# Start-up of the indexer: PSUM bank choice for the index-query tiles, order of the first RMS root and first index queries, and the pool engine's first key split

A Trainium2 kernel in raw Bass, reviewed for correctness before it was run.

## The reference

~~~python
import functools
import jax, jax.numpy as jnp
from jax import lax
import numpy as np
D_MODEL = 2048
BATCH = 1
SEQ = 256
DEPTH = 1
DEC_BATCH = 8
DEC_SEQ = 1
PAST_LEN = 1024
PAGE_SIZE = 128
N_META = 16
N_HEADS = 8
N_KV_HEADS = 2
HEAD_DIM = 128
ATTN_WIDTH = N_HEADS * HEAD_DIM
KV_WIDTH = N_KV_HEADS * HEAD_DIM
N_IDX_HEADS = 16
IDX_DIM = 64
TOPK_MAX = 256
POOL_WINDOWS = (2, 4, 8, 16)
POOL_WIDTH = D_MODEL - ATTN_WIDTH
POOL_GROUP = POOL_WIDTH // len(POOL_WINDOWS)
POOL_BUF = max(POOL_WINDOWS) - 1
MIX_WIDTH = ATTN_WIDTH + POOL_WIDTH
D_FF = 5632
CONV_WIDTH = 3
Q_BLOCK = 128
RMS_EPS = 1e-6
Q_END = ATTN_WIDTH
K_END = Q_END + KV_WIDTH
V_END = K_END + KV_WIDTH
IQ_END = V_END + N_IDX_HEADS * IDX_DIM
IK_END = IQ_END + IDX_DIM
IW_END = IK_END + N_IDX_HEADS
IN_COLS = IW_END + POOL_WIDTH
IN_OFFSETS = (Q_END, K_END, V_END, IQ_END, IK_END, IW_END)
kernel_name = "hymba_dsa_pool_convffn_step"
def _rmsnorm(x, g):
    xf = x.astype(jnp.float32)
    y = xf * lax.rsqrt(jnp.mean(xf * xf, axis=-1, keepdims=True) + RMS_EPS)
    return (y * g.astype(jnp.float32)).astype(x.dtype)
def _index_scores(iq, iw, ik):
    s = jnp.einsum('bqhd,bsd->bqsh', iq, ik).astype(jnp.float32) * (IDX_DIM ** -0.5)
    w = iw.astype(jnp.float32) * (N_IDX_HEADS ** -0.5)
    return jnp.einsum('bqsh,bqh->bqs', jax.nn.relu(s), w)
def _select_keys(scores, qpos, kpos, topk):
    admissible = kpos[None, None, :] <= qpos[None, :, None]
    scores = jnp.where(admissible, scores, -jnp.inf)
    _, idx = lax.top_k(scores, topk)
    valid = idx <= qpos[None, :, None]
    return idx, valid
def _attend_selected(q, k_sel, v_sel, valid):
    B, Q = q.shape[:2]
    qg = q.reshape(B, Q, N_KV_HEADS, N_HEADS // N_KV_HEADS, HEAD_DIM)
    s = jnp.einsum('bqgrd,bqkgd->bqgrk', qg, k_sel).astype(jnp.float32) * (HEAD_DIM ** -0.5)
    s = jnp.where(valid[:, :, None, None, :], s, -jnp.inf)
    p = jax.nn.softmax(s, axis=-1)
    o = jnp.einsum('bqgrk,bqkgd->bqgrd', p.astype(v_sel.dtype), v_sel)
    return o.reshape(B, Q, N_HEADS, HEAD_DIM)
def _to_blocks(a, n_blk):
    pad = n_blk * Q_BLOCK - a.shape[1]
    a = jnp.pad(a, [(0, 0), (0, pad)] + [(0, 0)] * (a.ndim - 2))
    return jnp.moveaxis(a.reshape((a.shape[0], n_blk, Q_BLOCK) + a.shape[2:]), 1, 0)
def _sparse_attn_prompt(q, k, v, iq, ik, iw, topk):
    B, T = q.shape[:2]
    n_blk = -(-T // Q_BLOCK)
    kpos = jnp.arange(T)
    gather = jax.vmap(lambda rows, ii: rows[ii])
    def block(args):
        qb, iqb, iwb, blk = args
        qpos = blk * Q_BLOCK + jnp.arange(Q_BLOCK)
        idx, valid = _select_keys(_index_scores(iqb, iwb, ik), qpos, kpos, topk)
        return _attend_selected(qb, gather(k, idx), gather(v, idx), valid)
    out = lax.map(block, (_to_blocks(q, n_blk), _to_blocks(iq, n_blk),
                          _to_blocks(iw, n_blk), jnp.arange(n_blk)))
    out = jnp.moveaxis(out, 0, 1).reshape(B, n_blk * Q_BLOCK, N_HEADS, HEAD_DIM)
    return out[:, :T]
def _sparse_attn_sample(q, k_new, v_new, iq, ik_new, iw, cache_k_l, cache_v_l, cache_kidx_l, page_table, topk):
    DB, DS = q.shape[:2]
    past = page_table.shape[1] * PAGE_SIZE
    ik_past = cache_kidx_l[page_table].reshape(DB, past, IDX_DIM)
    ik_all = jnp.concatenate([ik_past, ik_new.astype(ik_past.dtype)], axis=1)
    qpos = past + jnp.arange(DS)
    kpos = jnp.arange(past + DS)
    idx, valid = _select_keys(_index_scores(iq, iw, ik_all), qpos, kpos, topk)
    pidx = jnp.minimum(idx, past - 1)
    phys = jax.vmap(lambda pt, ii: pt[ii])(page_table, pidx // PAGE_SIZE)
    slot = pidx % PAGE_SIZE
    nidx = jnp.clip(idx - past, 0, DS - 1)
    gather = jax.vmap(lambda rows, ii: rows[ii])
    is_new = (idx >= past)[..., None, None]
    k_sel = jnp.where(is_new, gather(k_new, nidx), cache_k_l[phys, slot].astype(k_new.dtype))
    v_sel = jnp.where(is_new, gather(v_new, nidx), cache_v_l[phys, slot].astype(v_new.dtype))
    return _attend_selected(q, k_sel, v_sel, valid)
def _pool_mixer(u, buf, pos0, pool_w, pool_scale):
    T = u.shape[1]
    hp = jnp.concatenate([buf.astype(u.dtype), u], axis=1)
    upf = hp.astype(jnp.float32)
    csum = jnp.concatenate([jnp.zeros_like(upf[:, :1]), jnp.cumsum(upf, axis=1)], axis=1)
    pos = pos0 + jnp.arange(T)
    outs = []
    for g, w in enumerate(POOL_WINDOWS):
        cg = csum[..., g * POOL_GROUP:(g + 1) * POOL_GROUP]
        wsum = cg[:, POOL_BUF + 1:] - cg[:, POOL_BUF + 1 - w:POOL_BUF + 1 - w + T]
        cnt = jnp.minimum(pos + 1, w).astype(jnp.float32)[None, :, None]
        ug = upf[:, POOL_BUF:, g * POOL_GROUP:(g + 1) * POOL_GROUP]
        d = (wsum / cnt - ug).astype(u.dtype)
        outs.append(jnp.einsum('btc,cd->btd', d, pool_w[g]))
    y = jnp.concatenate(outs, axis=-1) * pool_scale
    return y, hp[:, -POOL_BUF:]
def _conv_ffn(x, buf, w_up, conv_w, conv_b, w_down):
    T = x.shape[1]
    h = jnp.einsum('btd,df->btf', x, w_up)
    hp = jnp.concatenate([buf.astype(h.dtype), h], axis=1)
    c = conv_b + conv_w[0] * hp[:, 0:T]
    for i in range(1, CONV_WIDTH):
        c = c + conv_w[i] * hp[:, i:i + T]
    gate, val = jnp.split(c, 2, axis=-1)
    y = jnp.einsum('btf,fd->btd', jax.nn.silu(gate) * val, w_down)
    return y, hp[:, -(CONV_WIDTH - 1):]
def _layer(x, attn_fn, pool_buf, conv_buf, pos0, w_in, w_o, pool_w, pool_scale,
           g_mix_pre, g_mix_post, g_ffn_pre, g_ffn_post, w_up, conv_w, conv_b, w_down):
    B, T, _ = x.shape
    h = _rmsnorm(x, g_mix_pre)
    proj = jnp.einsum('btd,dc->btc', h, w_in)
    q, k, v, iq, ik, iw, u = jnp.split(proj, IN_OFFSETS, axis=-1)
    q = q.reshape(B, T, N_HEADS, HEAD_DIM)
    k = k.reshape(B, T, N_KV_HEADS, HEAD_DIM)
    v = v.reshape(B, T, N_KV_HEADS, HEAD_DIM)
    iq = iq.reshape(B, T, N_IDX_HEADS, IDX_DIM)
    a = attn_fn(q, k, v, iq, ik, iw).reshape(B, T, ATTN_WIDTH)
    p, new_pool = _pool_mixer(u, pool_buf, pos0, pool_w, pool_scale)
    mix = jnp.concatenate([a, p.astype(a.dtype)], axis=-1)
    x = x + _rmsnorm(jnp.einsum('btm,md->btd', mix, w_o), g_mix_post)
    f, new_conv = _conv_ffn(_rmsnorm(x, g_ffn_pre), conv_buf, w_up, conv_w, conv_b, w_down)
    x = x + _rmsnorm(f, g_ffn_post)
    return x, k, v, ik, new_pool, new_conv
def setup_inputs(seed: int = 0) -> dict:
    key = jax.random.key(seed)
    ks = jax.random.split(key, 24)
    f32 = jnp.float32
    n_pages = PAST_LEN // PAGE_SIZE
    n_used = DEC_BATCH * n_pages
    n_pool = n_used + max(1, n_used // 4)
    nrm = lambda k, shape, s: jax.random.normal(k, shape, f32) * s
    page_table = jax.random.permutation(ks[0], n_pool)[:n_used].reshape(DEC_BATCH, n_pages).astype(jnp.int32)
    return {
        "x_prompt": nrm(ks[1], (BATCH, SEQ, D_MODEL), 1.0),
        "x_sample": nrm(ks[2], (DEC_BATCH, DEC_SEQ, D_MODEL), 1.0),
        "cache_k": nrm(ks[3], (DEPTH, n_pool, PAGE_SIZE, N_KV_HEADS, HEAD_DIM), 1.0),
        "cache_v": nrm(ks[4], (DEPTH, n_pool, PAGE_SIZE, N_KV_HEADS, HEAD_DIM), 1.0),
        "cache_kidx": nrm(ks[5], (DEPTH, n_pool, PAGE_SIZE, IDX_DIM), 1.0),
        "state_pool": nrm(ks[6], (DEPTH, DEC_BATCH, POOL_BUF, POOL_WIDTH), 1.0),
        "state_conv": nrm(ks[7], (DEPTH, DEC_BATCH, CONV_WIDTH - 1, 2 * D_FF), 1.0),
        "page_table": page_table,
        "meta_tokens": nrm(ks[8], (N_META, D_MODEL), 1.0),
        "w_in": nrm(ks[9], (DEPTH, D_MODEL, IN_COLS), D_MODEL ** -0.5),
        "w_o": nrm(ks[10], (DEPTH, MIX_WIDTH, D_MODEL), MIX_WIDTH ** -0.5),
        "pool_w": nrm(ks[11], (DEPTH, len(POOL_WINDOWS), POOL_GROUP, POOL_GROUP), POOL_GROUP ** -0.5),
        "pool_scale": 1.0 + nrm(ks[12], (DEPTH, POOL_WIDTH), 0.1),
        "g_mix_pre": 1.0 + nrm(ks[13], (DEPTH, D_MODEL), 0.02),
        "g_mix_post": 1.0 + nrm(ks[14], (DEPTH, D_MODEL), 0.02),
        "g_ffn_pre": 1.0 + nrm(ks[15], (DEPTH, D_MODEL), 0.02),
        "g_ffn_post": 1.0 + nrm(ks[16], (DEPTH, D_MODEL), 0.02),
        "w_up": nrm(ks[17], (DEPTH, D_MODEL, 2 * D_FF), D_MODEL ** -0.5),
        "conv_w": nrm(ks[18], (DEPTH, CONV_WIDTH, 2 * D_FF), CONV_WIDTH ** -0.5),
        "conv_b": nrm(ks[19], (DEPTH, 2 * D_FF), 0.01),
        "w_down": nrm(ks[20], (DEPTH, D_FF, D_MODEL), D_FF ** -0.5),
    }
def reference(x_prompt, x_sample, cache_k, cache_v, cache_kidx, state_pool, state_conv, page_table,
              meta_tokens, w_in, w_o, pool_w, pool_scale, g_mix_pre, g_mix_post, g_ffn_pre, g_ffn_post,
              w_up, conv_w, conv_b, w_down):
    B = x_prompt.shape[0]
    DS = x_sample.shape[1]
    meta = jnp.broadcast_to(meta_tokens[None].astype(x_prompt.dtype), (B, N_META, D_MODEL))
    xp = jnp.concatenate([meta, x_prompt], axis=1)
    xs = x_sample
    T_p = xp.shape[1]
    past = page_table.shape[1] * PAGE_SIZE
    topk_p = min(TOPK_MAX, T_p // 4)
    topk_s = min(TOPK_MAX, (past + DS) // 4)
    pool_buf0 = jnp.zeros((B, POOL_BUF, POOL_WIDTH), x_prompt.dtype)
    conv_buf0 = jnp.zeros((B, CONV_WIDTH - 1, 2 * D_FF), x_prompt.dtype)
    kp, vp, ikp, poolp, convp = [], [], [], [], []
    ks_, vs_, iks_, pools_, convs_ = [], [], [], [], []
    for l in range(DEPTH):
        wl = (w_in[l], w_o[l], pool_w[l], pool_scale[l], g_mix_pre[l], g_mix_post[l],
              g_ffn_pre[l], g_ffn_post[l], w_up[l], conv_w[l], conv_b[l], w_down[l])
        attn_p = functools.partial(_sparse_attn_prompt, topk=topk_p)
        xp, k1, v1, ik1, pl1, cv1 = _layer(xp, attn_p, pool_buf0, conv_buf0, 0, *wl)
        attn_s = functools.partial(_sparse_attn_sample, cache_k_l=cache_k[l], cache_v_l=cache_v[l],
                                   cache_kidx_l=cache_kidx[l], page_table=page_table, topk=topk_s)
        xs, k2, v2, ik2, pl2, cv2 = _layer(xs, attn_s, state_pool[l], state_conv[l], past, *wl)
        kp.append(k1); vp.append(v1); ikp.append(ik1); poolp.append(pl1); convp.append(cv1)
        ks_.append(k2); vs_.append(v2); iks_.append(ik2); pools_.append(pl2); convs_.append(cv2)
    y_prompt = xp[:, N_META:]
    y_sample = xs
    return (y_prompt, y_sample,
            jnp.stack(kp), jnp.stack(vp), jnp.stack(ikp), jnp.stack(poolp), jnp.stack(convp),
            jnp.stack(ks_), jnp.stack(vs_), jnp.stack(iks_), jnp.stack(pools_), jnp.stack(convs_))
_drawn_inputs = setup_inputs
def setup_inputs(seed=0):
    import zlib
    import numpy as np
    out = dict(_drawn_inputs(seed))
    spreads = {}
    factors = {'g_mix_post': 3.373, 'g_ffn_pre': 2.814, 'g_ffn_post': 4.982, 'conv_b': 6.811}
    for name, (base, spread) in spreads.items():
        noise = np.random.default_rng([zlib.crc32(name.encode()), seed]).standard_normal(out[name].shape)
        drawn = base * np.exp(spread * noise) if base else spread * noise
        out[name] = __import__('jax').numpy.asarray(drawn.astype(out[name].dtype))
    for name, factor in factors.items():
        out[name] = (out[name] * factor).astype(out[name].dtype)
    return out
~~~

## The kernel before

This version passed the check below.

Parts that the change does not touch are left out, as marked.

~~~python
from contextlib import ExitStack
import concourse.bass as bass
from concourse import mybir
import numpy as np
F32 = mybir.dt.float32
F32R = mybir.dt.float32r
I32 = mybir.dt.int32
U32 = mybir.dt.uint32
ALU = mybir.AluOpType
ACT = mybir.ActivationFunctionType
AX = mybir.AxisListType
P = 128
D_MODEL, SEQ, DB, PAST, PAGE = 2048, 256, 8, 1024, 128
N_META, HEADS, KV, HD = 16, 8, 2, 128
IDX_HEADS, IDX_DIM = 16, 64
POOL_WIDTH, POOL_BUF, D_FF = 1024, 15, 5632
TOPK_MAX, EPS = 256, 1e-6
WINDOWS = (2, 4, 8, 16)
TP = N_META + SEQ
T = TP + DB
CONV = 3
L = N_META - (CONV - 1)
TU = T - L
TG = T - N_META
KM = D_MODEL // P
PAGES = PAST // PAGE
CTX = PAST + 1
TOPK_P = min(TOPK_MAX, TP // 4)
TOPK_S = min(TOPK_MAX, CTX // 4)
FT = D_FF // P
IKW = IDX_DIM + IDX_HEADS
PAIRS = DB // 2
QT = [(L, 128, 128), (128, 128, 256), (256, 16, 272)]
READ = [128 - L, 128, 16]
SENT = -(-TOPK_P // 8) * 8 - TOPK_P
S_AT = [0, 128 + SENT, 384 + 2 * SENT]
S_W = 656 + 3 * SENT
A_AT = [0, 128, 384]
NEG = -3e38
BIG = 3e38
MASKED = -1e30
RING = 4
CW = 8 * P
C_IK = 0
C_IQ = C_IK + 2
C_PROJ = C_IQ + 16
C_WOP = C_PROJ + 40
C_WOA = C_WOP + 16
C_UP = C_WOA + 16
C_DOWN = C_UP + 4 * FT
DOWN_CUT = [0, 8, 16, 23, 30, 37, 44]
T_IK, T_IQ = 0, 1
T_PROJ = T_IQ + 8
T_WOP = T_PROJ + 20
T_WOA = T_WOP + 16
T_UP = T_WOA + 16
T_DOWN = T_UP + 2 * FT
Y_PARTS = [(0, 2), (2, 5), (5, 8), (8, 11)]
Y_POOL = [(11, 13), (13, 16)]
X_PARTS = [0, 2, 4, 8, 12, 16]
KEEP = 24
EARLY = 8
U0, K0, V0, Q0 = 0, 8, 10, 12
G1, G2, G3, G4, PSC = 0, 16, 32, 48, 64
CWT, CBT = 72, 72 + 3 * 2 * FT
PAR_W = CBT + 2 * FT
IDN, ONE, HREP, BLK, EXP8, M64, INV, DIX, EPC, M16 = 0, 128, 256, 384, 392, 456, 464, 528, 529, 530
CON_W = 546
def shape_constants():
# ... lines 70 to 84 left out
    for (q0, nq, nk), at in zip(QT, S_AT):
        for q in range(P):
            s[q, at:at + min(q0 + q + 1, nk)] = 0.0
        s[:, at + nk:at + nk + SENT] = BIG
    return c, s
class Steps:
    def __init__(self, eng, sem):
# ... lines 92 to 100 left out
def build_program(nc, a):
    ctx = ExitStack()
    def sem(name):
        return ctx.enter_context(nc.semaphore(name))
    def sb(name, shape, dt=F32, at=None):
        return (at or ctx).enter_context(nc.sbuf_tensor(name, shape, dt))
# ... lines 107 to 161 left out
    S = sb("S", [P, S_W], at=at_1)
    W = sb("W", [P, S_W], at=at_1)
# ... lines 164 to 167 left out
    U = mixed[:, 0:8 * (POOL_BUF + T)].rearrange("p (j t) -> p j t", j=8)
    UW = POOL_BUF + TP
# ... lines 170 to 172 left out
    def v_slot(b):
        return kring[:, b % 2] if b % 4 < 2 else vring[:, b % 2]
    x1 = mixed[:, :].rearrange("p (k t) -> p k t", k=KM)
    iq = short[0:IDX_DIM, 0:4 * T].rearrange("p (h t) -> p h t", h=4)
# ... lines 177 to 186 left out
    outs = outs_rows[0:HEADS, :].rearrange("h (b e) -> h b e", b=DB)
    probsT = short[:, 3204:3204 + 512].rearrange("p (g c) -> p g c", g=PAGES)
    x0 = part
    partf = part[:, :, :].rearrange("p k t -> p (k t)")
    poolw = partf[:, 0:2048].rearrange("p (g k d) -> p g k d", g=4, k=2)
    poolst = partf[:, 2048:2048 + 960].rearrange("p (j b s) -> p j b s", j=8, b=DB)
    end_1 = at_1
    end_1.close()
    at_2 = ExitStack()
    g_hi = sb("g_hi", [P, FT, TG], F32R, at_2)
    g_lo = sb("g_lo", [P, FT, TG], F32R, at_2)
    cst = sb("cst", [P, 2, 2 * FT, DB], at=at_2)
    up = sb("up", [P, 2, 2, TU], at=at_2)
    act = sb("act", [P, 2, TG], at=at_2)
    uplast = sb("uplast", [P, 2 * FT, 2 + DB], at=at_2)
    at_2.close()
    at_h.close()
    at_3 = ExitStack()
    x2 = sb("x2", [P, KM, TG], at=at_3)
    o2 = sb("o2", [P, KM, TG], at=at_3)
    at_3.close()
    bank = [ctx.enter_context(nc.psum_tensor(f"bank{i}", [P, 512], F32)) for i in range(8)]
    misc = bank[7]
    def out_by_head(g):
        return bank[4][:, 0:P].rearrange("p (b g h) -> p g h b", b=DB, g=KV)[:, g, 4 * g:4 * g + 4, :]
    kscr = nc.dram_tensor("kscr", [DB * PAGES, P, KV * PAGE], F32).ap()
    vscr = nc.dram_tensor("vscr", [DB * PAGES, P, KV * HD], F32).ap()
    xscr = nc.dram_tensor("xscr", [P, KM, TG], F32).ap()
    raw_loaded = [sem(f"raw_loaded{i}") for i in range(RING)]
    hi_ready = sem("hi_ready")
    lo_pool = sem("lo_pool")
    lo_dve = sem("lo_dve")
    chunk_used = sem("chunk_used")
    tile_freed = sem("tile_freed")
    x_loaded = [sem(f"x_loaded{i}") for i in range(len(X_PARTS) - 1)]
    par_loaded = sem("par_loaded")
    conv_par_loaded = sem("conv_par_loaded")
    con_loaded = sem("con_loaded")
    s_loaded = sem("s_loaded")
    pt_loaded = sem("pt_loaded")
    poolw_loaded = sem("poolw_loaded")
    kix_ready = sem("kix_ready")
    kidx_loaded = sem("kidx_loaded")
    scr_loaded = sem("scr_loaded")
    k_loaded = [sem(f"k_loaded{i}") for i in range(2)]
    v_loaded = [sem(f"v_loaded{i}") for i in range(4)]
    x1_loaded = sem("x1_loaded")
# ... lines 234 to 251 left out
    iwq_done = sem("iwq_done")
    iq_ready = sem("iq_ready")
    iq_used = sem("iq_used")
    relu_ready = sem("relu_ready")
# ... lines 256 to 281 left out
    k_lo_dve = sem("k_lo_dve")
    k_lo_pool = sem("k_lo_pool")
    q_hi_ready = sem("q_hi_ready")
    q_lo_ready = sem("q_lo_ready")
# ... lines 286 to 318 left out
    def lo_wait(eng, r, cj):
# ... lines 320 to 325 left out
        elif (cj - C_UP) % 2 == 0:
            eng.wait_ge(lo_pool, 2 * r + EARLY + C_UP - C_PROJ + (cj - C_UP) // 2 + 1)
        else:
            eng.wait_ge(lo_dve, 2 * r + C_PROJ - EARLY + (cj - C_UP + 1) // 2)
    def hi_chunk(act_eng, r, cj, width=CW):
# ... lines 331 to 342 left out
    def key_pages(c):
        return slice(PAGES // 2 * c, PAGES // 2 * (c + 1))
    def key_low(eng, ops, done, b, c):
        eng.wait_ge(k_hi_ready, 2 * b + c + 1)
        if b:
# ... lines 348 to 351 left out
    def scale_rms(ops, k0, k1):
        by_token = rms[:, N_META:].unsqueeze(1).broadcast_to([P, k1 - k0, TG])
        return ops.tensor_tensor(o2[:, k0:k1, :], o2[:, k0:k1, :], by_token, ALU.mult)
    def down_width(cj):
        i = (cj - C_DOWN) % 6
        return (DOWN_CUT[i + 1] - DOWN_CUT[i]) * P
    with nc.Block() as block:
        def load_x(eng, n):
# ... lines 360 to 362 left out
        def _(sp):
            def load(r, cj, src, width=CW):
                if not isinstance(r, int):
                    lo_wait(sp, r - 1, cj) if cj >= C_UP else lo_wait(sp, r, cj - RING)
                elif 4 * r + cj >= RING:
                    lo_wait(sp, 0, 4 * r + cj - RING)
                sp.dma_start(raw[:, cj % RING, 0:width], src).then_inc(raw_loaded[cj % RING], 16)
            for n in range(5):
                if n % 2 == 0:
                    load_x(sp, n)
                else:
                    j = n // 2
                    load(0, C_IK + j, a["w_ik"][:, j * 8 * IKW:(j + 1) * 8 * IKW], 8 * IKW)
# ... lines 376 to 403 left out
            def load_k(b):
                if b >= 2:
                    sp.wait_ge(k_lo_dve, b - 1)
                    sp.wait_ge(k_lo_pool, b - 1)
                sp.dma_start(kring[:, b % 2], kv_src[0][b]).then_inc(k_loaded[b % 2], 16)
            def load_v(b):
                if b < 2:
                    sp.wait_ge(k_lo_dve, DB - 1 + b)
                    sp.wait_ge(k_lo_pool, DB - 1 + b)
                if b in (2, 3):
                    sp.wait_ge(kq_used, 2 * DB)
                if b >= 4:
                    sp.wait_ge(spv_done if b % 2 else vq_used, b // 2 - 1)
                sp.dma_start(v_slot(b), kv_src[1][b]).then_inc(v_loaded[b % 4], 16)
            def load_wo(n):
# ... lines 419 to 478 left out
            sp.wait_ge(copied, 32)
        @block.gpsimd
        def _(pool):
            nc.gpsimd.memset(idle[:, :], 0.0).then_inc(idle_ready, 1)
            nc.gpsimd.memset(iqbd, 0.0).then_inc(zeroed, 1)
            nc.gpsimd.memset(qbd[:, :], 0.0).then_inc(zeroed, 1)
            nc.gpsimd.memset(qnew[:, :], 0.0).then_inc(zeroed, 1)
            nc.gpsimd.memset(U[:, :, 0:POOL_BUF], 0.0).then_inc(zeroed, 1)
            pool.dma_start(ptab[0:64, :], a["pages_even"].broadcast_to([64, PAIRS * PAGES])).then_inc(pt_loaded, 16)
            pool.dma_start(ptab[64:128, :], a["pages_odd"].broadcast_to([64, PAIRS * PAGES])).then_inc(pt_loaded, 16)
            pool.dma_start(ptrow[:, :], a["pages"]).then_inc(pt_loaded, 16)
            pool.dma_start(con[:, :], a["con"]).then_inc(con_loaded, 16)
            for c in range(EARLY):
                lo_chunk(pool, nc.gpsimd, lo_pool, 0, c, 8 * IKW if c < C_IQ else CW)
            pool.wait_ge(kix_ready, 1)
            kidx_rows = a["cache_kidx"]
            for b in range(PAIRS):
                for g in range(PAGES):
                    n = b * PAGES + g
                    nc.gpsimd.indirect_dma_start(
                        kidx[:, b, g * PAGE:(g + 1) * PAGE], None, kidx_rows,
                        bass.IndirectOffsetOnAxis(ap=kix[:, n:n + 1], axis=0)).then_inc(kidx_loaded, 16)
            with pool.Fori(0, (C_WOP - C_PROJ) // 4) as i:
                for j in range(4):
                    lo_chunk(pool, nc.gpsimd, lo_pool, i, C_PROJ + j)
            key_low(pool, nc.gpsimd, k_lo_pool, 0, 1)
            for n in range(12):
                if 4 <= n < 11:
                    key_low(pool, nc.gpsimd, k_lo_pool, n - 3, 1)
                lo_chunk(pool, nc.gpsimd, lo_pool, 0, C_WOP + n)
            with pool.Fori(0, (C_UP - C_WOP - 12) // 4) as i:
                for j in range(4):
                    lo_chunk(pool, nc.gpsimd, lo_pool, i, C_WOP + 12 + j)
            for j in (0, 2):
                lo_chunk(pool, nc.gpsimd, lo_pool, 0, C_UP + j)
            pool.wait_ge(x1_loaded, 64)
            for k in range(KM):
                pool.wait_ge(o_scaled, k + 1)
                nc.gpsimd.tensor_tensor(x1[:, k, L:], x1[:, k, L:], part[:, k, L:], ALU.add).then_inc(xt_ready, 1)
            with pool.Fori(1, FT) as i:
                for j in (0, 2):
                    lo_chunk(pool, nc.gpsimd, lo_pool, i, C_UP + j)
            with pool.Fori(0, KM // 2) as i:
                for j in range(0, 12, 2):
                    lo_chunk(pool, nc.gpsimd, lo_pool, 3 * i, C_DOWN + j, down_width(C_DOWN + j))
            pool.wait_ge(rms_ready, 4)
            for n, (k0, k1) in enumerate(Y_POOL):
                scale_rms(nc.gpsimd, k0, k1).then_inc(o_scaled_pool, 1)
            for n, (k0, k1) in enumerate(Y_POOL):
                pool.wait_ge(o_scaled_pool, n + 1)
                nc.gpsimd.tensor_tensor(o2[:, k0:k1, :], x2[:, k0:k1, :], o2[:, k0:k1, :], ALU.add).then_inc(y_pool, 1)
        @block.scalar
        def _(act_eng):
# ... lines 532 to 543 left out
                    hi_chunk(ae, 0, C_IK + k // 7, 8 * IKW)
                if k == 13:
                    hi_chunk(ae, 0, C_IQ)
                nc.scalar.activation(h_hi[:, k, :], x0[:, k, :], ACT.Copy,
                                     scale=par[:, G1 + k:G1 + k + 1]).then_inc(h_hi_ready, 1)
            hi_chunk(ae, 0, C_IQ + 1)
            for k in range(KM):
                if k == 8:
                    hi_chunk(ae, 0, C_IQ + 2)
                    hi_chunk(ae, 0, C_IQ + 3)
                if k >= 4:
                    ae.wait_ge(sq_used, k - 3)
                nc.scalar.activation(squares[k % 4], x0[:, k, :], ACT.Square).then_inc(sq_ready, 1)
            ae.dma_start(par[:, CWT:], a["par"][:, CWT:]).then_inc(conv_par_loaded, 16)
            ae.dma_start(S[:, :], a["causal"]).then_inc(s_loaded, 16)
            ae.dma_start(a["old_pool"], a["state_pool_rows"]).then_inc(copied, 16)
            ae.dma_start(a["old_conv"], a["state_conv_rows"]).then_inc(copied, 16)
            def root(n, first=0):
                ae.wait_ge(sum_ready, n)
                nc.scalar.activation(rms[:, first:], misc[:, first:T], ACT.Ln, scale=1.0 / D_MODEL,
                                     bias=con[:, EPC:EPC + 1]).then_inc(ln_ready, 1)
                ae.wait_ge(ln_ready, n)
                nc.scalar.activation(rms[:, first:], rms[:, first:], ACT.Exp, scale=-0.5).then_inc(root_ready, 1)
            root(1)
            hi_chunk(ae, 0, C_IQ + 4)
            hi_chunk(ae, 0, C_IQ + 5)
            ae.wait_ge(h_lo_ready, KM)
            ae.dma_start(partf[:, 0:2048], a["pool_w"]).then_inc(poolw_loaded, 16)
            ae.dma_start(partf[:, 2048:2048 + 960], a["state_pool"]).then_inc(poolw_loaded, 16)
            IDX_SCALE = float(IDX_DIM) ** -0.5 * float(IDX_HEADS) ** -0.5
            def relu_head(h, p):
                ae.wait_ge(iq_used, h + 1)
                if not isinstance(h, int) or h >= 2:
                    ae.wait_ge(relu_used, h - 1)
                nc.scalar.activation(relu[:, p, :], bank[2 + 2 * p][:, 0:384], ACT.Relu,
                                     scale=IDX_SCALE).then_inc(relu_ready, 1)
            for t in (1, 2):
                if t > 1:
                    hi_chunk(ae, 0, C_IQ + 2 * t + 2)
                    hi_chunk(ae, 0, C_IQ + 2 * t + 3)
                for p in range(2):
                    relu_head(2 * (t - 1) + p, p)
            with ae.Fori(1, 3) as i:
                for t in (1, 2):
                    hi_chunk(ae, i, C_IQ + 2 * t + 2)
                    hi_chunk(ae, i, C_IQ + 2 * t + 3)
                    for p in range(2):
                        relu_head(4 * i + 2 * (t - 1) + p, p)
            for h in range(12, 16):
                relu_head(h, h % 2)
# ... lines 594 to 635 left out
            SCALE = float(HD) ** -0.5
# ... lines 637 to 661 left out
            for n, (c0, c1) in enumerate(((0, 512), (512, 1024), (1024, 1025))):
                src = bank[6 + n][0:64, :] if n < 2 else mxs[:, 2:3]
                nc.scalar.activation(probs[:, c0:c1], src, ACT.Exp, scale=SCALE,
                                     bias=mxs[:, 4:5], accum_out=dens[:, n:n + 1]).then_inc(sexp_done, 1)
# ... lines 666 to 689 left out
            hi_chunk(ae, 0, C_WOA + 3 + KM)
            root(2, L)
            for k in range(KM):
                ae.wait_ge(xt_ready, k + 1)
# ... lines 694 to 697 left out
            ae.dma_start(xscr, x1[:, :, N_META:]).then_inc(x_spilled, 16)
            root(3, L)
            ae.wait_ge(conv_par_loaded, 16)
            def conv_bias(r, p, v):
# ... lines 702 to 709 left out
            def ffn_pair(r, p, last=False, first=False):
                widths = [down_width(C_DOWN + j) if last else CW for j in range(4)]
                hi_chunk(ae, r, C_UP + 4, widths[0])
                if not first:
# ... lines 714 to 744 left out
                down_tile(3 * i, i, 1, False)
            down_tile(3 * (KM // 2 - 1), KM // 2 - 1, 0, False, True)
            down_tile(3 * (KM // 2 - 1), KM // 2 - 1, 1, False, True)
            root(4, N_META)
        @block.vector
        def _(dve):
            st = Steps(dve, dve_step)
            mul = ALU.mult
            st.link(nc.vector.memset(sumsq[:, :], 0.0))
            st.link(nc.vector.memset(den[:, :], 1.0))
            dve.wait_ge(par_loaded, 16)
            for k in range(KM):
                dve.wait_ge(h_hi_ready, k + 1)
                nc.vector.scalar_tensor_tensor(h_lo[:, k, :], x0[:, k, :], par[:, G1 + k:G1 + k + 1],
                                               h_hi[:, k, :].bitcast(F32), ALU.mult,
                                               ALU.subtract).then_inc(h_lo_ready, 1)
            new_even, new_odd = slice(TP, T, 2), slice(TP + 1, T, 2)
            dve.wait_ge(pt_loaded, 48)
            dve.wait_ge(con_loaded, 16)
            nc.vector.tensor_scalar(kix[:, :], ptab[:, :], float(IDX_DIM), con[:, DIX:DIX + 1],
                                    ALU.mult, ALU.add).then_inc(kix_ready, 1)
            dve.wait_ge(zeroed, 4)
            def index_queries(t):
                ps = bank[(T_IQ + t) % 2]
                dve.wait_ge(chunk_used, C_IQ + 2 * t + 2)
                if t >= 2:
                    dve.wait_ge(iq_used, 2 * t - 2)
                for e in range(2):
                    h = 2 * t + e
                    src = slice(64 * e, 64 * e + 64)
                    for half, new in ((0, new_even), (1, new_odd)):
                        off = h + 16 * half
                        st.then(nc.vector.tensor_tensor(
                            iqbd[64 * half:64 * half + 64, off:off + 160 * (PAIRS - 1) + 1:160],
                            ps[src, new], rms[src, new], mul))
                    st.then(nc.vector.tensor_tensor(iq3[:, 16 * h:16 * h + 16], ps[src, TP - 16:TP],
                                                    rms[src, TP - 16:TP], mul))
                for e in range(2):
                    src = slice(64 * e, 64 * e + 64)
                    ins = nc.vector.tensor_tensor(iq[:, 2 * (t % 2) + e, L:], ps[src, L:T], rms[src, L:], mul)
                    if e:
                        ins.then_inc(iq_ready, 1)
                    else:
                        st.then(ins)
                dve.wait_ge(iq_ready, t + 1)
            def inv_rms(n, first=0):
                r, v, y = rms[:, first:], var[:, first:], root_sb[:, first:]
                dve.wait_ge(ln_ready, n)
                nc.vector.tensor_scalar(v, misc[:, first:T], 1.0 / D_MODEL, EPS,
                                        ALU.mult, ALU.add).then_inc(var_ready, 1)
                dve.wait_ge(var_ready, n)
                dve.wait_ge(root_ready, n)
                st.link(nc.vector.scalar_tensor_tensor(y, r, -0.5, r, mul, mul))
                st.link(nc.vector.tensor_tensor(y, y, v, mul))
                nc.vector.scalar_tensor_tensor(r, y, 1.5, r, ALU.add, mul).then_inc(rms_ready, 1)
                dve.wait_ge(rms_ready, n)
            def add_squares(n, squares, first=0):
                dve.wait_ge(sq_ready, n)
                nc.vector.tensor_tensor(sumsq[:, first:], sumsq[:, first:], squares[:, first:],
                                        ALU.add).then_inc(sq_used, 1)
                dve.wait_ge(sq_used, n)
            for k in range(KM):
                add_squares(k + 1, squares[k % 4])
            inv_rms(1)
            index_queries(0)
            dve.wait_ge(chunk_used, C_IK + 2)
            ps = bank[6]
            st.then(nc.vector.tensor_tensor(ikT[:, :], ps[0:64, 0:T], rms[0:64, :], mul))
            st.then(nc.vector.tensor_tensor(iknew[0:64, :], ps[0:64, new_even], rms[0:64, new_even], mul))
            st.then(nc.vector.tensor_tensor(iknew[64:128, :], ps[0:64, new_odd], rms[0:64, new_odd], mul))
            st.link(nc.vector.tensor_tensor(iwT[:, :], ps[64:80, 0:T], rms[64:80, :], mul))
            for n in range(2):
                ins = nc.vector.tensor_tensor(
                    iwx[:, n, :].rearrange("p (h q) -> p h q", h=8),
                    con[0:16, IDN + 8 * n:IDN + 8 * n + 8].unsqueeze(2).broadcast_to([16, 8, 16]),
                    iwT[:, TP - 16:TP].unsqueeze(1).broadcast_to([16, 8, 16]), mul)
                st.then(ins) if n == 0 else ins.then_inc(tile_freed, 1)
            dve.wait_ge(iw_ready, 1)
            st.then(nc.vector.tensor_copy(iwq[:, 0:32], misc[:, 0:32]))
            for n in range(2):
                st.then(nc.vector.tensor_tensor(iwq3[:, n, :], misc[:, 80 + 16 * n:96 + 16 * n],
                                                con[:, M16:M16 + 16], mul))
            st.link(nc.vector.tensor_tensor(iwblk[:, :], misc[:, 64:72], con[:, BLK:BLK + DB], mul))
            dve.wait_ge(s_loaded, 16)
            def index_sum(h):
                dve.wait_ge(relu_ready, h + 1)
                for n, (q0, nq, nk) in enumerate(QT[:2]):
                    acc = S[0:nq, S_AT[n]:S_AT[n] + nk]
                    ins = nc.vector.scalar_tensor_tensor(
                        acc, relu[0:nq, h % 2, A_AT[n]:A_AT[n] + nk], iwq[0:nq, 16 * n + h:16 * n + h + 1], acc,
                        ALU.mult, ALU.add)
                    if n == 0:
                        st.then(ins)
                    else:
                        ins.then_inc(relu_used, 1)
                dve.wait_ge(relu_used, h + 1)
            for t in range(8):
                if t in range(2, 7):
                    lo_chunk(dve, nc.vector, lo_dve, 0, C_IQ + 2 * t + 2)
                    lo_chunk(dve, nc.vector, lo_dve, 0, C_IQ + 2 * t + 3)
                if t >= 2:
                    index_sum(2 * t - 4)
                    index_sum(2 * t - 3)
                if t:
                    index_queries(t)
            for h in range(12, 16):
                index_sum(h)
# ... lines 852 to 855 left out
            def prompt_round(n):
                for q, (q0, nq, nk) in enumerate(QT):
                    src = (S if n == 0 else W)[0:nq, S_AT[q]:S_AT[q] + nk + SENT]
                    st.then(nc.vector.max(top8[0:nq, q, :], src))
                st.wait()
                for q, (q0, nq, nk) in enumerate(QT):
                    src = (S if n == 0 else W)[0:nq, S_AT[q]:S_AT[q] + nk + SENT]
                    st.then(nc.vector.match_replace(W[0:nq, S_AT[q]:S_AT[q] + nk + SENT], top8[0:nq, q, :], src, NEG))
                st.wait()
            def sample_round(n):
                src = (Ss if n == 0 else Ws)[:, :]
                st.link(nc.vector.max(top8s[:, :], src))
                st.link(nc.vector.match_replace(Ws[:, :], top8s[:, :], src, NEG))
            def tile_ready(t):
                dve.wait_ge(chunk_used, C_PROJ + 2 * t + 2)
                return bank[(T_PROJ + t) % 2]
            ROUNDS_P = (TOPK_P + SENT) // 8
            ROUNDS_S = TOPK_S // 8
            rounds_s = iter(range(ROUNDS_S))
            rounds_p = iter(range(ROUNDS_P))
            for t in range(U0, U0 + 8):
                for _ in range(3 if t < 2 else 1 if t < 5 else 0):
                    prompt_round(next(rounds_p))
                ps = tile_ready(t)
                nc.vector.tensor_tensor(U[:, t, POOL_BUF:POOL_BUF + T], ps[:, 0:T], rms[:, :],
                                        mul).then_inc(tile_freed, 1)
                if t == 1:
# ... lines 883 to 921 left out
            for t in range(K0, K0 + 4):
                ps = tile_ready(t)
                dst = kT[:, t - K0, :] if t < V0 else vT[:, t - V0, :]
                ins = nc.vector.tensor_tensor(dst, ps[:, 0:T], rms[:, :], mul)
                ins.then_inc(tile_freed, 1)
                pool_group(t - K0)
                if t < V0:
                    sample_round(next(rounds_s))
            for t in range(Q0, Q0 + HEADS):
                h = t - Q0
                sample_round(next(rounds_s))
                if h:
                    sample_round(next(rounds_s))
                ps = tile_ready(t)
                off = (h // 4) * 64 + h
                st.then(nc.vector.tensor_tensor(qbd[:, off:off + 136 * (DB - 1) + 1:136], ps[:, TP:T],
                                                rms[:, TP:T], mul))
                st.then(nc.vector.tensor_tensor(qnew[:, off:off + 8 * (DB - 1) + 1:8], ps[:, TP:T],
                                                rms[:, TP:T], mul))
                nc.vector.tensor_tensor(qT[:, h, L:TP], ps[:, L:TP], rms[:, L:TP], mul).then_inc(tile_freed, 1)
            for j in range(8):
                dve.wait_ge(pmix_hi, j + 1)
# ... lines 944 to 947 left out
            SCALE = float(HD) ** -0.5
# ... lines 949 to 951 left out
            def masked_scores(h):
# ... lines 953 to 955 left out
                for n, (q0, nq, nk) in enumerate(QT):
                    src = bank[2][0:nq, A_AT[n]:A_AT[n] + nk] if n < 2 else bank[3][0:nq, 0:nk]
                    st.then(nc.vector.tensor_tensor_reduce(
                        prob[0:nq, h % 2, A_AT[n]:A_AT[n] + nk], src, W[0:nq, S_AT[n]:S_AT[n] + nk], 1.0, -BIG,
# ... lines 960 to 967 left out
            masked_scores(0)
            key_low(dve, nc.vector, k_lo_dve, 0, 0)
            dve.wait_ge(q_hi_ready, 1)
            nc.vector.tensor_tensor(q_lo[:, :], qbd[:, :], q_hi[:, :].bitcast(F32), ALU.subtract).then_inc(q_lo_ready, 1)
            for h in range(HEADS):
# ... lines 973 to 979 left out
                if h + 1 < DB:
                    key_low(dve, nc.vector, k_lo_dve, h + 1, 0)
                w_o_pool(h)
                if h + 1 < HEADS:
# ... lines 984 to 1071 left out
            def conv_taps(r, v, p):
# ... lines 1073 to 1080 left out
                if v:
                    st.link(ins)
                else:
                    ins.then_inc(conv_ready, 1)
            def gated(r, p):
# ... lines 1086 to 1092 left out
            def ffn_pair(r, p, last=False, first=False):
                widths = [down_width(C_DOWN + j) if last else CW for j in range(4)]
                if not first:
                    gated(r - 1, 1 - p)
# ... lines 1097 to 1101 left out
            STEPS_PER_PAIR = 7
# ... lines 1103 to 1142 left out
        def _(pe):
# ... lines 1144 to 1160 left out
                    last.then_inc(chunk_used, 1)
            def keep_clock(n):
                for _ in range(n):
                    mm(bank[5][:, 0:P], idle[:, :], idle[:, :], start=True, stop=True)
            pe.wait_ge(idle_ready, 1)
            HALF = [list(range(8)), list(range(8, 16))]
            out = bank[6][0:IKW, 0:T]
            keep_clock(16)
            for k in range(KM):
                if k % 8 == 0:
                    lo_wait(pe, 0, C_IK + k // 8)
                pe.wait_ge(h_lo_ready, k + 1)
                s, i = k // 8, k % 8
                w_hi, w_lo = (w[:, s, i * IKW:(i + 1) * IKW] for w in (hi, lo))
                mm(out, w_hi, h_hi[:, k, :], start=(k == 0), stop=False)
                mm(out, w_hi, h_lo[:, k, :], start=False, stop=False)
                last = mm(out, w_lo, h_hi[:, k, :], start=False, stop=(k == KM - 1))
                if i == 7:
                    last.then_inc(chunk_used, 1)
            def total(n, used, first):
                pe.wait_ge(sq_used, used)
                mm(misc[:, first:T], con[:, ONE:ONE + P], sumsq[:, first:], start=True, stop=True).then_inc(sum_ready, 1)
            def q_idx_tile(r, t, between=None):
                out = bank[(T_IQ + t) % 2][:, L:T]
                for j in range(2):
                    stream_tile(r, [C_IQ + 2 * t + j], [HALF[j]], h_hi, h_lo, out, L, part_of=(j, 2))
                    if between and j == 0:
                        between()
            def index_scores(h, p, e):
                if not isinstance(h, int) or h >= 2:
                    pe.wait_ge(relu_ready, h - 1)
                for n, (q0, nq, nk) in enumerate(QT[:2]):
                    o = bank[2 + 2 * e][0:nq, A_AT[n]:A_AT[n] + nk]
                    last = mm(o, iq[:, 2 * p + e, q0:q0 + nq], ikT[:, 0:nk], start=True, stop=True)
                last.then_inc(iq_used, 1)
            def weights_turned():
                pe.wait_ge(tile_freed, 1)
                tr, ident = nc.tensor.transpose, con[0:16, IDN:IDN + 16]
                for n, (q0, nq, nk) in enumerate(QT[:2]):
                    tr(misc[0:nq, 16 * n:16 * n + 16], iwT[:, q0:q0 + nq], ident)
                for n in range(2):
                    mm(misc[:, 80 + 16 * n:96 + 16 * n], iwx[:, n, :], con[0:16, ONE:ONE + 16], start=True, stop=True)
                mm(misc[:, 64:72], con[0:16, HREP:HREP + P], iwT[:, TP:T], start=True, stop=True).then_inc(iw_ready, 1)
            def q_idx_pair(r, n):
                for t in (1, 2):
                    pe.wait_ge(iq_ready, 2 * n + t - 1)
                    q_idx_tile(r, t)
                    pe.wait_ge(iq_ready, 2 * n + t)
                    for e in range(2):
                        index_scores(4 * n + 2 * (t - 1) + e, (t - 1) % 2, e)
            ident = con[:, IDN:IDN + P]
            q_idx_tile(0, 0)
            pe.wait_ge(con_loaded, 16)
            q_idx_tile(0, 1, between=lambda: total(1, KM, 0))
            pe.wait_ge(iq_ready, 1)
            q_idx_tile(0, 2)
            weights_turned()
            for t in range(2):
                pe.wait_ge(iq_ready, t + 1)
                for e in range(2):
                    index_scores(2 * t + e, t, e)
            with pe.Fori(1, 3) as i:
                q_idx_pair(i, i)
            pe.wait_ge(iq_ready, 6)
            q_idx_tile(0, 7)
            pe.wait_ge(iq_ready, 7)
            for h in (12, 13):
                index_scores(h, 0, h - 12)
            pe.wait_ge(iq_ready, 8)
            for n in range(2):
                last = mm(bank[3 + 2 * n][:, 0:TP], iq3[:, P * n:P * n + P], ikT[:, 0:TP], start=True, stop=True)
            last.then_inc(score3_done, 1)
            for h in (14, 15):
                index_scores(h, 1, h - 14)
            pe.wait_ge(relu3_ready, 2)
            for n in range(2):
                last = mm(misc[0:16, 128:128 + TP], iwq3[:, n, :], relu3[n], start=(n == 0), stop=(n == 1))
            last.then_inc(sum3_done, 1)
            def proj_tile(r, t, n, first=0):
                if isinstance(n, int) and n < T_PROJ + 2:
                    pe.wait_ge(iq_ready, n - 2)
                else:
                    pe.wait_ge(tile_freed, n - T_PROJ)
                stream_tile(r, [C_PROJ + 2 * t, C_PROJ + 2 * t + 1], HALF, h_hi, h_lo,
# ... lines 1245 to 1287 left out
            def attention_scores(h):
# ... lines 1289 to 1291 left out
                for n, (q0, nq, nk) in enumerate(QT):
                    o = bank[2][0:nq, A_AT[n]:A_AT[n] + nk] if n < 2 else bank[3][0:nq, 0:nk]
                    last = mm(o, qT[:, h, q0:q0 + nq], kT[:, g, 0:nk], start=True, stop=True)
                last.then_inc(score_done, 1)
            def sample_scores(b):
                for c, (low, bk) in enumerate(((k_lo_dve, bank[6]), (k_lo_pool, bank[7]))):
                    pe.wait_ge(low, b + 1)
                    for g in range(KV):
# ... lines 1300 to 1313 left out
            def sample_values(b):
# ... lines 1315 to 1318 left out
                for n in range(PAGES):
                    last = mm(o, probsT[:, n, cols], v_slot(b)[:, n, :], start=False, stop=(n == PAGES - 1))
                last.then_inc(vq_used if b % 2 == 0 else spv_done, 1)
            pe.wait_ge(tile_freed, 21)
            pe.wait_ge(pmix_lo, 6)
# ... lines 1324 to 1328 left out
            for h in range(HEADS):
# ... lines 1330 to 1344 left out
                if h + 1 < HEADS:
                    attention_scores(h + 1)
                    sample_scores(h + 1)
                else:
                    sample_mask()
                    w_o_tile(8)
# ... lines 1351 to 1372 left out
            for b in range(DB):
                pe.wait_ge(outs_act if b % 4 < 2 else outs_dve, b // 4 + 1)
                for g in range(KV):
                    at = (2 * b + g) * HEADS
# ... lines 1377 to 1381 left out
            for j in range(KM):
                if j < 2:
                    pe.wait_ge(tile_freed, 36 + j)
                else:
                    pe.wait_ge(o_ready, j - 1)
                stream_tile(0, [C_WOA + j], [HALF[0]], h_hi, h_lo, bank[(T_WOA + j) % 2][:, L:T], L)
# ... lines 1388 to 1391 left out
            for k in range(KM):
# ... lines 1393 to 1404 left out
                if k < KM - 1:
                    ins.then_inc(sq_used, 1)
                else:
                    ins.then_inc(sum_ready, 1)
            def up_tile(r, v):
# ... lines 1410 to 1417 left out
            KD = [list(range(DOWN_CUT[j], DOWN_CUT[j + 1])) for j in range(6)]
            def down_tile(r, i, t, ready=None):
                if isinstance(i, int) and i == 0:
                    pe.wait_ge(up_ready, 2 * FT - 1 + t)
                else:
                    pe.wait_ge(sq_ready, 3 * KM + 2 * i + t - 1)
                stream_tile(r, [C_DOWN + 6 * t + j for j in range(6)], KD, g_hi, g_lo,
# ... lines 1425 to 1432 left out
_OUTS = {
# ... lines 1434 to 1436 left out
def kernel(**inputs):
# ... lines 1438 to 1440 left out
    def tiles(w, cols):
        k, n = w.shape
        return np.ascontiguousarray(
            w.reshape(k // P, P, n // cols, cols).transpose(2, 1, 0, 3)).reshape(n // cols, P, -1)
    def features(x):
        n = x.shape[-1]
        x = np.moveaxis(x, -1, 0)
        return np.ascontiguousarray(np.moveaxis(x.reshape((n // P, P) + x.shape[1:]), 1, 0))
    def pairs(x):
        s = x.shape[:-1]
        return np.moveaxis(x.reshape(s + (2, FT, P)), -3, -2).reshape(s + (2 * D_FF,))
    w_in = f["w_in"][0]
    q_end, k_end = HEADS * HD, HEADS * HD + KV * HD
# ... lines 1454 to 1483 left out
    for n, v in arrays.items():
        maps["in_" + n] = np.ascontiguousarray(v)
        ap[n] = nc.dram_tensor("in_" + n, v.shape, mybir.dt.from_np(v.dtype), kind="ExternalInput").ap()
    for n, shape in _OUTS.items():
        ap[n] = nc.dram_tensor("out_" + n, shape, F32, kind="ExternalOutput").ap()
# ... lines 1489 to 1491 left out
    def rows(x):
        return np.ascontiguousarray(x.transpose(2, 1, 0)).reshape(x.shape[2], -1)
    y, k, v, u, ik = rows(o["y"]), rows(o["k"]), rows(o["v"]), rows(o["u"]), np.ascontiguousarray(o["ik"].T)
    last = rows(o["uplast"]).reshape(2 + DB, FT, 2, P).transpose(0, 2, 1, 3).reshape(2 + DB, 2 * D_FF)
    kv = (KV, HD)
    return (
        y[:SEQ][None], y[SEQ:][:, None],
        k[:TP].reshape((1, 1, TP) + kv), v[:TP].reshape((1, 1, TP) + kv), ik[:TP][None, None],
# ... lines 1500 to 1505 left out
~~~

## The change

The change removes stalls around the first index-query tiles. Tile 2 gets its own PSUM bank through `q_idx_bank`, so the tensor engine no longer waits for the vector engine to drain tile 0. The vector engine handles the index keys and head weights before tile 0's queries, so `weights_turned` can start sooner. The scalar engine splits chunks `C_IQ + 4` and `C_IQ + 5` before the first root, and the pool engine's first key split moves behind three output-weight chunks.

~~~diff
--- before.py
+++ after.py
@@ -206,8 +206,10 @@
     o2 = sb("o2", [P, KM, TG], at=at_3)
     at_3.close()
     bank = [ctx.enter_context(nc.psum_tensor(f"bank{i}", [P, 512], F32)) for i in range(8)]
     misc = bank[7]
+    def q_idx_bank(t):
+        return bank[3 if t == 2 else (T_IQ + t) % 2]
     def out_by_head(g):
         return bank[4][:, 0:P].rearrange("p (b g h) -> p g h b", b=DB, g=KV)[:, g, 4 * g:4 * g + 4, :]
     kscr = nc.dram_tensor("kscr", [DB * PAGES, P, KV * PAGE], F32).ap()
     vscr = nc.dram_tensor("vscr", [DB * PAGES, P, KV * HD], F32).ap()
@@ -500,10 +502,11 @@
                         bass.IndirectOffsetOnAxis(ap=kix[:, n:n + 1], axis=0)).then_inc(kidx_loaded, 16)
             with pool.Fori(0, (C_WOP - C_PROJ) // 4) as i:
                 for j in range(4):
                     lo_chunk(pool, nc.gpsimd, lo_pool, i, C_PROJ + j)
-            key_low(pool, nc.gpsimd, k_lo_pool, 0, 1)
             for n in range(12):
+                if n == 3:
+                    key_low(pool, nc.gpsimd, k_lo_pool, 0, 1)
                 if 4 <= n < 11:
                     key_low(pool, nc.gpsimd, k_lo_pool, n - 3, 1)
                 lo_chunk(pool, nc.gpsimd, lo_pool, 0, C_WOP + n)
             with pool.Fori(0, (C_UP - C_WOP - 12) // 4) as i:
@@ -563,11 +566,11 @@
                 nc.scalar.activation(rms[:, first:], misc[:, first:T], ACT.Ln, scale=1.0 / D_MODEL,
                                      bias=con[:, EPC:EPC + 1]).then_inc(ln_ready, 1)
                 ae.wait_ge(ln_ready, n)
                 nc.scalar.activation(rms[:, first:], rms[:, first:], ACT.Exp, scale=-0.5).then_inc(root_ready, 1)
-            root(1)
             hi_chunk(ae, 0, C_IQ + 4)
             hi_chunk(ae, 0, C_IQ + 5)
+            root(1)
             ae.wait_ge(h_lo_ready, KM)
             ae.dma_start(partf[:, 0:2048], a["pool_w"]).then_inc(poolw_loaded, 16)
             ae.dma_start(partf[:, 2048:2048 + 960], a["state_pool"]).then_inc(poolw_loaded, 16)
             IDX_SCALE = float(IDX_DIM) ** -0.5 * float(IDX_HEADS) ** -0.5
@@ -764,9 +767,9 @@
             nc.vector.tensor_scalar(kix[:, :], ptab[:, :], float(IDX_DIM), con[:, DIX:DIX + 1],
                                     ALU.mult, ALU.add).then_inc(kix_ready, 1)
             dve.wait_ge(zeroed, 4)
             def index_queries(t):
-                ps = bank[(T_IQ + t) % 2]
+                ps = q_idx_bank(t)
                 dve.wait_ge(chunk_used, C_IQ + 2 * t + 2)
                 if t >= 2:
                     dve.wait_ge(iq_used, 2 * t - 2)
                 for e in range(2):
@@ -805,9 +808,8 @@
                 dve.wait_ge(sq_used, n)
             for k in range(KM):
                 add_squares(k + 1, squares[k % 4])
             inv_rms(1)
-            index_queries(0)
             dve.wait_ge(chunk_used, C_IK + 2)
             ps = bank[6]
             st.then(nc.vector.tensor_tensor(ikT[:, :], ps[0:64, 0:T], rms[0:64, :], mul))
             st.then(nc.vector.tensor_tensor(iknew[0:64, :], ps[0:64, new_even], rms[0:64, new_even], mul))
@@ -818,8 +820,9 @@
                     iwx[:, n, :].rearrange("p (h q) -> p h q", h=8),
                     con[0:16, IDN + 8 * n:IDN + 8 * n + 8].unsqueeze(2).broadcast_to([16, 8, 16]),
                     iwT[:, TP - 16:TP].unsqueeze(1).broadcast_to([16, 8, 16]), mul)
                 st.then(ins) if n == 0 else ins.then_inc(tile_freed, 1)
+            index_queries(0)
             dve.wait_ge(iw_ready, 1)
             st.then(nc.vector.tensor_copy(iwq[:, 0:32], misc[:, 0:32]))
             for n in range(2):
                 st.then(nc.vector.tensor_tensor(iwq3[:, n, :], misc[:, 80 + 16 * n:96 + 16 * n],
@@ -1180,9 +1183,9 @@
             def total(n, used, first):
                 pe.wait_ge(sq_used, used)
                 mm(misc[:, first:T], con[:, ONE:ONE + P], sumsq[:, first:], start=True, stop=True).then_inc(sum_ready, 1)
             def q_idx_tile(r, t, between=None):
-                out = bank[(T_IQ + t) % 2][:, L:T]
+                out = q_idx_bank(t)[:, L:T]
                 for j in range(2):
                     stream_tile(r, [C_IQ + 2 * t + j], [HALF[j]], h_hi, h_lo, out, L, part_of=(j, 2))
                     if between and j == 0:
                         between()
@@ -1211,9 +1214,8 @@
             ident = con[:, IDN:IDN + P]
             q_idx_tile(0, 0)
             pe.wait_ge(con_loaded, 16)
             q_idx_tile(0, 1, between=lambda: total(1, KM, 0))
-            pe.wait_ge(iq_ready, 1)
             q_idx_tile(0, 2)
             weights_turned()
             for t in range(2):
                 pe.wait_ge(iq_ready, t + 1)
~~~

## The check

The check is the build for the chip, then a run in the instruction-level simulator with its race detector on. The run must end, and the outputs must be finite and agree with the reference within bounds. The ways it can end:

A. it passes
B. a data race: two accesses to the same memory (SBUF, PSUM or DRAM) that nothing orders, a PSUM bank conflict among them
C. a semaphore race: a wait that different increments can meet, or an increment or clear that is not ordered with a wait and can change what the wait sees
D. deadlock or hang: instructions wait on each other for ever, whether the build finds the cycle, the simulator stops, or the run times out
E. NaN or inf turns up in an output or on the way
F. wrong values: finite, but they differ from the reference by more than the check allows
G. a read of memory that was never written or still holds another tile's data, or an access out of bounds
H. the build refuses the kernel: no space, an operand or instruction that the hardware rules do not allow, or a check of the builder such as low-precision accumulation
I. the chip stops the program with an error

## The review, before the run

**PSUM banks of the index-query tiles (least trust).** `q_idx_bank(t)` returns `bank[3 if t == 2 else (T_IQ + t) % 2]` with `T_IQ = 1`. It is called on both sides, but the two sides do not pass the same kind of `t`.

The vector engine runs `for t in range(8)` in Python and calls `index_queries(t)` with the absolute tile number. It therefore reads banks 1, 0, 3, 0, 1, 0, 1, 0 for tiles 0 to 7.

The tensor engine calls `q_idx_tile(0, 0)`, `(0, 1)` and `(0, 2)`, then enters `with pe.Fori(1, 3) as i: q_idx_pair(i, i)`, then calls `q_idx_tile(0, 7)`. Inside `q_idx_pair` the code is `for t in (1, 2): ... q_idx_tile(r, t)`, where `t` is relative to the trip. Chunk numbers advance by four per trip, as `4 * r + cj` in the loader shows, so the tile is `2*r + t`. Trip 1 makes tiles 3 and 4, and trip 2 makes tiles 5 and 6.

The old parity formula gave the same bank for relative and absolute `t`, because `2*r` is even. The new special case does not:
- Tile 3 (relative 1): PE bank 0, DVE bank 0.
- Tile 4 (relative 2): PE bank 3, DVE bank 1.
- Tile 5: PE bank 0, DVE bank 0.
- Tile 6 (relative 2): PE bank 3, DVE bank 1.

After the change, bank 1 is written by tile 0 and not again until projection tile 0. That tile waits for `iq_ready` ≥ 7, which is after `index_queries(6)`. So at tiles 4 and 6 the vector engine reads tile 0's finished product. Heads 8, 9, 12 and 13 receive the queries of heads 0 and 1, in `iq`, `iq3` and `iqbd` alike.

**Does a race or an unwritten read appear first?** Bank 1 holds written data, and `chunk_used` orders the write before the read. Bank 3 is rewritten by tile 4 after `iq_ready` ≥ 3, which means tile 2 has been read. Tile 6's product is never read. The `score3` matmul overwrites it on the same engine after `iq_ready` ≥ 8. `index_scores` uses banks 2 and 4, and `keep_clock` uses bank 5. Nothing is unordered, and the data is merely the wrong tile's.

**Size of the error.** Four of sixteen index heads are wrong for prompt and sample rows. The selection keeps 68 of 272 prompt keys and 256 of 1025 sample keys, so many selected keys change. The attention outputs then change, and `g_mix_post` scales that branch by about 3.4. The error is finite and far above rounding.

**Removed `pe.wait_ge(iq_ready, 1)`.** Tile 2 now writes bank 3, which is idle then, so the wait was not needed. Tile 3 in bank 0 waits for `iq_ready` ≥ 2. Safe.

**Moved `index_queries(0)`.** `tile_freed` reaches 1 before it, `weights_turned` needs only that, and `iq_ready` 1 follows before the wait on `iw_ready`. There is no cycle. The counts of `iq_ready` and `tile_freed` are unchanged.

**Moved `root(1)`.** With four ring slots, chunks 6 and 7 need chunks 2 and 3 used. PE finishes those in tile 0, before `total` needs `sq_used`, and the squares precede these chunks on the scalar engine. `misc` is overwritten by `weights_turned` only after `tile_freed` 1, which follows both reads of the sum. Safe.

**Moved `key_low(..., 0, 1)`.** It now follows low chunks `C_WOP` to `C_WOP + 2`. With a ring of four, these need only projection chunks to be used. The order of increments on `k_lo_pool` is unchanged. The scalar and load order there is partly left out, so a small chance of a cycle remains.

**Shapes, dtypes, space.** The slices and F32 banks are unchanged and nothing is allocated. Nothing here makes NaN.

Chances: A 2%, B 3%, C 1%, D 5%, E 1%, F 86%, G 1%, H 1%, I 0%.

Forecast: F

## The result

The version gave wrong values.

~~~text
output 0 (1, 256, 2048): relative error 1.597e-01 (under 2e-2 is asked for); farthest at (0, 249, 1167): 11.390186309814453 for 4.751274108886719
output 1 (8, 1, 2048): relative error 1.000e-01 (under 2e-2 is asked for); farthest at (2, 0, 1242): 1.8380024433135986 for 4.621706008911133
output 2 (1, 1, 272, 2, 128): relative error 4.501e-07 (under 2e-2 is asked for); farthest at (0, 0, 143, 1, 50): 1.616011381149292 for 1.6160138845443726
output 3 (1, 1, 272, 2, 128): relative error 4.471e-07 (under 2e-2 is asked for); farthest at (0, 0, 160, 1, 22): 4.584834575653076 for 4.584837913513184
output 4 (1, 1, 272, 64): relative error 4.494e-07 (under 2e-2 is asked for); farthest at (0, 0, 98, 45): -2.678074359893799 for -2.67807674407959
output 5 (1, 1, 15, 1024): relative error 4.539e-07 (under 2e-2 is asked for); farthest at (0, 0, 12, 753): 1.6532036066055298 for 1.653206467628479
output 6 (1, 1, 2, 11264): relative error 1.015e-01 (under 2e-2 is asked for); farthest at (0, 0, 1, 5063): -5.530978202819824 for -4.050890922546387
output 7 (1, 8, 1, 2, 128): relative error 4.581e-07 (under 2e-2 is asked for); farthest at (0, 2, 0, 0, 63): -1.8051199913024902 for -1.8051223754882812
output 8 (1, 8, 1, 2, 128): relative error 4.360e-07 (under 2e-2 is asked for); farthest at (0, 3, 0, 0, 60): -2.2760121822357178 for -2.2760138511657715
output 9 (1, 8, 1, 64): relative error 4.474e-07 (under 2e-2 is asked for); farthest at (0, 6, 0, 3): 1.1716827154159546 for 1.1716811656951904
output 10 (1, 8, 15, 1024): relative error 1.188e-07 (under 2e-2 is asked for); farthest at (0, 7, 14, 1011): 2.2293152809143066 for 2.229310989379883
output 11 (1, 8, 2, 11264): relative error 7.738e-02 (under 2e-2 is asked for); farthest at (0, 2, 1, 1132): 0.9719225168228149 for 2.19865345954895
~~~

## The repair

A later version passed the same check. Against the failing version:

~~~diff
--- before.py
+++ after.py
@@ -1178,19 +1178,19 @@
                 mm(out, w_hi, h_hi[:, k, :], start=(k == 0), stop=False)
                 mm(out, w_hi, h_lo[:, k, :], start=False, stop=False)
                 last = mm(out, w_lo, h_hi[:, k, :], start=False, stop=(k == KM - 1))
                 if i == 7:
                     last.then_inc(chunk_used, 1)
             def total(n, used, first):
                 pe.wait_ge(sq_used, used)
                 mm(misc[:, first:T], con[:, ONE:ONE + P], sumsq[:, first:], start=True, stop=True).then_inc(sum_ready, 1)
             def q_idx_tile(r, t, between=None):
-                out = q_idx_bank(t)[:, L:T]
+                out = (q_idx_bank(t) if isinstance(r, int) else bank[(T_IQ + t) % 2])[:, L:T]
                 for j in range(2):
                     stream_tile(r, [C_IQ + 2 * t + j], [HALF[j]], h_hi, h_lo, out, L, part_of=(j, 2))
                     if between and j == 0:
                         between()
             def index_scores(h, p, e):
                 if not isinstance(h, int) or h >= 2:
                     pe.wait_ge(relu_ready, h - 1)
                 for n, (q0, nq, nk) in enumerate(QT[:2]):
                     o = bank[2 + 2 * e][0:nq, A_AT[n]:A_AT[n] + nk]
~~~

## Why

**The fault.** The change gives index-query tile 2 its own PSUM bank with `return bank[3 if t == 2 else (T_IQ + t) % 2]`. Both engines call this helper, but `t` means different things at the two call sites.

The vector engine calls `index_queries(t)` from `for t in range(8)`, so its `t` is the absolute tile number. The tensor engine makes tiles 3 to 6 inside `with pe.Fori(1, 3) as i: q_idx_pair(i, i)`. There, `for t in (1, 2)` gives a number relative to the trip. The waits `2 * n + t - 1` and `2 * n + t` show that the absolute tile is `2 * n + t`.

With `T_IQ = 1` the banks are:
- Tiles 0, 1 and 2: banks 1, 0 and 3 on both engines.
- Trip 1, `t = 1` (tile 3): bank 0 on both.
- Trip 1, `t = 2` (tile 4): the tensor engine writes bank 3, the vector engine reads bank 1.
- Trip 2, `t = 1` (tile 5): bank 0 on both.
- Trip 2, `t = 2` (tile 6): the tensor engine writes bank 3, the vector engine reads bank 1.
- Tile 7: bank 0 on both.

The old parity formula survived this because `2 * n` is even. The test `t == 2` does not.

**How the message comes about.** Bank 1 still holds tile 0 when tiles 4 and 6 are read. Its next writer is the first projection tile, which waits for `iq_ready` at 7. Index heads 8, 9, 12 and 13 therefore get the queries of heads 0 and 1. These go to `iq` for the first two prompt blocks, to `iq3` for the last 16 prompt tokens and to `iqbd` for the samples.

The index scores change, so the top-k selection and the attention output change too. No checker objects earlier. The data read in bank 1 was written, and `chunk_used` orders that write before the read. Each reuse of bank 3 is ordered as well.

The printed errors fit. The key, value, index-key and pool outputs agree to within 5e-7, so those projections, the first RMS and the new order of `root(1)` gave right results there. The four wrong outputs, 0, 1, 6 and 11, all lie after attention, with errors of 1.6e-1, 1.0e-1, 1.0e-1 and 7.7e-2.

**The repair.** One line changes: `out = (q_idx_bank(t) if isinstance(r, int) else bank[(T_IQ + t) % 2])[:, L:T]`. Outside the loop `r` is 0 and `t` is absolute, so the helper is right. Inside the loop `r` is the loop variable, and parity gives banks 0 and 1 for relative 1 and 2. That matches the vector engine at all of tiles 3 to 6.

Tile 4 now writes bank 1 after `iq_ready` reaches 3, when tile 0 has been read. Tile 6 writes it after 5, when tile 4 has been read. This is a cure: every product is read from the bank that holds it.

The rest of the change stays in the passing version and has nothing to do with the fault. This covers the removed `pe.wait_ge(iq_ready, 1)` and the moved `root(1)`, `index_queries(0)` and `key_low`.

**Not settled.** No intermediate values are printed, so the wrong heads are derived from the code. How many selected keys changed was not measured.

## On a chip

On a chip the same wrong outputs should be expected with no error raised, because at tiles 4 and 6 the two engines address different banks whatever the timing, and the accesses are ordered. This rests on the code; no chip run is shown.

## The review in hindsight

The review found the fault and chose the right letter. The deciding step was to ask what `t` means at each call: "the two sides do not pass the same kind of `t`". It then listed the bank on both engines for each of tiles 3 to 6 instead of checking only the tiles called outside the loop, where the helper agrees.

It also explained why the previous version had been safe, since `2*r` is even, and why this is not a race or an unwritten read. Following bank 1 to its next writer, through the projection tile's wait on `iq_ready`, showed that the stale data is tile 0's. Together with the order given by `chunk_used` and the ordered reuse of bank 3, that favoured F over B and G.

The moves it called safe are all kept in the version that passes. Its size estimate was only qualitative, which sufficed: the errors are about four to eight times the bound.

## What to carry to other kernels

When a formula that maps a tile number to a buffer gains a special case, check at every call site whether the number is absolute or relative to a loop trip. A parity formula tolerates an even offset, while an equality test does not. Write out the buffer per tile for the producer and the consumer over every trip. A mismatch can be fully ordered and read only written data, and then, as here, the race detector stays silent and it is the comparison with the reference that fails.
